# A change to a kernel

A Trainium2 kernel in raw Bass. Each change is traced through the code before it is run; then its result is given, and at the end why.

## The inputs

From the reference program:

~~~python
D_MODEL = 1024
BATCH = 1
SEQ = 256
DEPTH = 1
DEC_BATCH = 1
DEC_SEQ = 512
PAST_LEN = 128
MIX_WIDTH = D_MODEL
HG_HEADS = 4
HG_KEY_DIM = 128
HG_VAL_DIM = (MIX_WIDTH // 2) // HG_HEADS
HG_FWIDTH = HG_HEADS * HG_KEY_DIM
HG_WIDTH = HG_HEADS * HG_VAL_DIM
HG_CHUNK = 64
DA_HEADS = 4
DA_QK_DIM = 64
DA_VAL_DIM = 2 * DA_QK_DIM
DA_QK_WIDTH = DA_HEADS * 2 * DA_QK_DIM
DA_WIDTH = DA_HEADS * DA_VAL_DIM
ROT_DIM = DA_QK_DIM // 4
ROPE_THETA = 500000.0
Q_BLOCK = 128
N_EXPERTS = 16
CAPACITY_FACTOR = 2
D_FF = 2816
NORM_EPS = 1e-6
IN_WIDTHS = (HG_FWIDTH, HG_FWIDTH, HG_FWIDTH, HG_WIDTH, HG_WIDTH, DA_QK_WIDTH, DA_QK_WIDTH, DA_WIDTH)
IN_WIDTH = HG_FWIDTH * 3 + HG_WIDTH * 2 + DA_QK_WIDTH * 2 + DA_WIDTH
kernel_name = "hymba_hgrn2_diffattn_ec_moe_encoder"
_drawn_inputs = setup_inputs
def setup_inputs(seed: int = 0) -> dict:
    key = jax.random.key(seed)
    ks = jax.random.split(key, 20)
    def nrm(k, shape, scale):
        return jax.random.normal(k, shape, jnp.float32) * scale
    def gain(k, shape):
        return 1.0 + 0.02 * jax.random.normal(k, shape, jnp.float32)
    return {
        "x_prompt": nrm(ks[0], (BATCH, SEQ, D_MODEL), 1.0),
        "x_sample": nrm(ks[1], (DEC_BATCH, DEC_SEQ, D_MODEL), 1.0),
        "norm1_w": gain(ks[2], (DEPTH, D_MODEL)),
        "w_in": nrm(ks[3], (DEPTH, D_MODEL, IN_WIDTH), D_MODEL ** -0.5),
        "hg_lb_fwd": nrm(ks[4], (DEPTH + 1, HG_FWIDTH), 0.1),
        "hg_lb_bwd": nrm(ks[5], (DEPTH + 1, HG_FWIDTH), 0.1),
        "hg_norm_w": gain(ks[6], (DEPTH, HG_VAL_DIM)),
        "q_norm_w": gain(ks[7], (DEPTH, DA_QK_DIM)),
        "k_norm_w": gain(ks[8], (DEPTH, DA_QK_DIM)),
        "lambda_q1": nrm(ks[9], (DEPTH, DA_QK_DIM), 0.1),
        "lambda_k1": nrm(ks[10], (DEPTH, DA_QK_DIM), 0.1),
        "lambda_q2": nrm(ks[11], (DEPTH, DA_QK_DIM), 0.1),
        "lambda_k2": nrm(ks[12], (DEPTH, DA_QK_DIM), 0.1),
        "subln_w": gain(ks[13], (DEPTH, DA_VAL_DIM)),
        "w_out": nrm(ks[14], (DEPTH, MIX_WIDTH, D_MODEL), MIX_WIDTH ** -0.5),
        "norm2_w": gain(ks[15], (DEPTH, D_MODEL)),
        "router_w": nrm(ks[16], (DEPTH, D_MODEL, N_EXPERTS), D_MODEL ** -0.5),
        "w1": nrm(ks[17], (DEPTH, N_EXPERTS, D_MODEL, D_FF), D_MODEL ** -0.5),
        "w3": nrm(ks[18], (DEPTH, N_EXPERTS, D_MODEL, D_FF), D_MODEL ** -0.5),
        "w2": nrm(ks[19], (DEPTH, N_EXPERTS, D_FF, D_MODEL), D_FF ** -0.5),
    }
def setup_inputs(seed=0):
    import zlib
    import numpy as np
    out = dict(_drawn_inputs(seed))
    spreads = {}
    factors = {'hg_lb_fwd': 8.0,
     'hg_lb_bwd': 8.0,
     'hg_norm_w': 4.407,
     'q_norm_w': 3.783,
     'k_norm_w': 4.399,
     'lambda_q1': 5.688,
     'lambda_k1': 8.0,
     'subln_w': 3.867,
     'norm2_w': 4.108,
     'lambda_q2': 7.163,
     'lambda_k2': 8.0}
    for name, (base, spread) in spreads.items():
        noise = np.random.default_rng([zlib.crc32(name.encode()), seed]).standard_normal(out[name].shape)
        drawn = base * np.exp(spread * noise) if base else spread * noise
        out[name] = __import__('jax').numpy.asarray(drawn.astype(out[name].dtype))
    for name, factor in factors.items():
        out[name] = (out[name] * factor).astype(out[name].dtype)
    return out
~~~

## The kernel

This version passes the check below. Parts that the changes do not touch are left out, as marked.

~~~python
from contextlib import ExitStack
import numpy as np
import concourse.bass as bass
from concourse import mybir
F32 = mybir.dt.float32
F32R = mybir.dt.float32r
U32 = mybir.dt.uint32
U8 = mybir.dt.uint8
ALU = mybir.AluOpType
ACT = mybir.ActivationFunctionType
AX = mybir.AxisListType
P = 128
D = 1024
KT = D // P
PROMPT, SAMPLE = 256, 512
T = PROMPT + SAMPLE
TILES = T // P
PROMPT_TILES = PROMPT // P
FIRST_TILE = [0, 0, 2, 2, 2, 2]
KEY_TILES = [2, 2, 4, 4, 4, 4]
HEADS = 4
HW = HEADS * P
EPS = 1e-6
QK_DIM = 64
LAM_INIT = 0.2
HC = 256
PIECES = 8 * HW // HC
FM_PIECES = 3 * HW // HC
FM_UNITS = 3 * HEADS
TM_UNITS = (PIECES - FM_PIECES) * TILES
LEVELS = [64, 32, 16, 8, 4, 2, 1]
NL = len(LEVELS)
PER_HEAD = 1 + NL
LUS = HEADS * PER_HEAD
LAG = 3
LU_AT = [LAG + i * (TM_UNITS - LAG) // LUS for i in range(LUS)]
STAGES = 4
STATE_UNITS = [(0, 0), (1, 1), (0, 2), (1, 5), (0, 3), (1, 4), (0, 4), (1, 3)]
ATT_UNITS = TILES * HEADS
WO_AT = TILES + 1
NORM_AT = ATT_UNITS
PROBS = 3
EXPERTS = 16
FF = 2816
FT = FF // P
CAP_P, CAP_S = 2 * PROMPT // EXPERTS, 2 * SAMPLE // EXPERTS
SLOTS = CAP_P + CAP_S
FC = 352
NFC = FF // FC
W2_KT = [3, 3, 3, 3, 3, 3, 2, 2]
W2_AT = [sum(W2_KT[:j]) for j in range(len(W2_KT))]
CHUNKS = 2 * NFC + len(W2_KT)
RING = 6
SPLIT = 3
EARLY = 2
CHUNK = 3 * D
TILES_AFTER = [FC * (c + 1) // P for c in range(NFC)]
T_PER_EXPERT = NFC + 2
def build(nc, x, norm1, w_in, lbf, lbb, hgw, qw, kw, lams, subw, w_out, norm2, rw, w1, w3, w2,
          ident_d, masks_d, cos_d, sin_d, out, tm_d, xt_d):
    perm = ExitStack()
    def sb(stack, name, shape, dt=F32, side="left"):
        return stack.enter_context(nc.sbuf_tensor(name, shape, dt, side=side))
    def sem(name):
        return perm.enter_context(nc.semaphore(name))
    ident = sb(perm, "ident", [P, P])
# ... lines 67 to 74 left out
    lb_raw = sb(perm, "lb_raw", [P, 2, 2, HEADS])
    lb_max = sb(perm, "lb_max", [P, 2, HEADS])
    lb = sb(perm, "lb", [P, 2, HEADS])
    one_minus_lb = sb(perm, "one_minus_lb", [P, 2, HEADS])
    token = sb(perm, "token", [SLOTS, EXPERTS], U32)
    gates = sb(perm, "gates", [SLOTS, EXPERTS])
    stat1 = sb(perm, "stat1", [P, TILES])
    rstd1 = sb(perm, "rstd1", [P, TILES])
# ... lines 83 to 97 left out
    x_in = sb(first, "x_in", [P, TILES, D])
    x_scaled = sb(first, "x_scaled", [P, TILES, D])
    norm1_bc = sb(first, "norm1_bc", [P, D])
# ... lines 101 to 113 left out
    before = ExitStack()
# ... lines 115 to 122 left out
    xh = sb(right, "x_high", [P, KT, T], F32R, "right")
    xlo = sb(right, "x_low", [P, KT, T], F32R, "right")
# ... lines 125 to 170 left out
    hid_l = sb(moe, "hid_low", [P, FT, SLOTS], F32R)
    xe = sb(moe, "xe", [SLOTS, D])
    xeh = sb(moe, "xe_high", [P, KT, SLOTS], F32R)
    xel = sb(moe, "xe_low", [P, KT, SLOTS], F32R)
    y_sb = sb(moe, "y_rows", [SLOTS, D])
    ch = [sb(moe, f"chunk_high{i}", [P, CHUNK], F32R) for i in range(SPLIT)]
    cl = [sb(moe, f"chunk_low{i}", [P, CHUNK], F32R) for i in range(SPLIT)]
    pair = [perm.enter_context(nc.psum_tensor(f"pair{i}", [P, 1024], F32)) for i in range(4)]
    PA, PB, PC, PD = pair
    consts_in = sem("consts_in")
    lb_in = sem("lb_in")
    masks_in = sem("masks_in")
    masks_done = sem("masks_done")
    norm2_in = sem("norm2_in")
    x_tile_in = [sem(f"x_tile_in{i}") for i in range(TILES)]
    w_in_sem = [sem(f"w_piece_in{i}") for i in range(2)]
    setup_v = sem("setup_v")
    setup_a = sem("setup_a")
    x_sq = sem("x_sq")
    x_std = sem("x_std")
    x_rstd = sem("x_rstd")
    xs_ready = sem("xs_ready")
    x_t = sem("x_t")
    xh_done = sem("xh_done")
    xl_done = sem("xl_done")
    wh_done = sem("w_high_done")
# ... lines 197 to 281 left out
    silu_done = sem("silu_done")
    hid_done = sem("hid_done")
    t_mm = sem("t_mm")
    th_done = sem("t_high_done")
    tl_done = sem("t_low_done")
    xe_in = sem("xe_in")
    y_ev = sem("y_evacuated")
    y_out = sem("y_scattered")
    y_free = sem("y_rows_free")
    NCONST = 9
    def tile(t):
        return slice(t * P, (t + 1) * P)
    def level_of(i):
        h, j = divmod(i, PER_HEAD)
        return (h, None) if j == 0 else (h, j - 1)
    def levels_to(i):
        return i + 1 - (i // PER_HEAD + 1)
    def split_slot_free(hc):
        old = hc - 2
        return (fm_mm, 2 * old + 2) if old < FM_PIECES else (tm_mm, TILES * (old - FM_PIECES + 1))
    def scores_of(a):
        return pair[a % 2]
    def logits_bank(t):
        return PA[0:EXPERTS, (t % 2) * 512:(t % 2) * 512 + P]
    def chunk_view(buf, c):
        if c < 2 * NFC:
            return buf[:, 0:KT * FC].rearrange("p (k n) -> p k n", k=KT)
        k = W2_KT[c - 2 * NFC]
        return buf[:, 0:k * D].rearrange("p (k n) -> p k n", k=k)
    def chunk_size(c):
        return KT * FC if c < 2 * NFC else W2_KT[c - 2 * NFC] * D
    def load_chunk(sp, e, c, ahead=0):
        if c < 2 * NFC:
            w, c0 = (w1, w3)[c % 2], c // 2 * FC
            src = w.rearrange("e d n -> (e d) n")[bass.ds(e * D + ahead * D, D), c0:c0 + FC]
        else:
            j = c - 2 * NFC
            src = w2.rearrange("e f n -> (e f) n")[bass.ds(e * FF + (ahead * FF + W2_AT[j] * P), W2_KT[j] * P), :]
        src = src.rearrange("(k p) n -> p k n", p=P)
        sp.dma_start(chunk_view(ring[c % RING], c), src).then_inc(raw_in[c % RING], 16)
    block = perm.enter_context(nc.Block())
    @block.sync
    def _(sp):
        with nc.allow_non_contiguous_dma(reason="small constants in a transposed layout"):
            sp.dma_start(ident[:, :], ident_d).then_inc(consts_in, 16)
            for t in range(TILES):
                sp.dma_start(x_in[:, t, :], x[tile(t), :]).then_inc(x_tile_in[t], 16)
                if t == 0:
                    sp.dma_start(norm1_bc[:, :], norm1.partition_broadcast(P)).then_inc(consts_in, 16)
            for hc in range(2):
                sp.dma_start(raw_w[hc][:, :, :],
                             w_in[:, hc * HC:(hc + 1) * HC].rearrange("(k p) n -> p k n", p=P)).then_inc(w_in_sem[hc], 16)
            for i, d_lb in enumerate((lbf, lbb)):
                for r in range(2):
                    sp.dma_start(lb_raw[:, i, r, :], d_lb[r, :].rearrange("(h k) -> k h", k=P)).then_inc(lb_in, 16)
            for i, w in enumerate((hgw, subw)):
                sp.dma_start(norm_w[:, i, :], w.partition_broadcast(P)).then_inc(consts_in, 16)
            for i, w in enumerate((qw, kw)):
                sp.dma_start(qk_w[:, i, :], w.partition_broadcast(P)).then_inc(consts_in, 16)
            sp.dma_start(cos[:, :, :], cos_d).then_inc(consts_in, 16)
            sp.dma_start(sin[:, :, :], sin_d).then_inc(consts_in, 16)
            sp.dma_start(lam4[:, :, :], lams.partition_broadcast(P)).then_inc(consts_in, 16)
            sp.wait_ge(x_t, TILES)
            sp.dma_start(masks_f[:, :, :], masks_d).then_inc(masks_in, 16)
            for hc in range(PIECES):
                if hc + 2 < PIECES:
                    sp.wait_ge(wl_done, hc + 1)
                    c0 = (hc + 2) * HC
                    sp.dma_start(raw_w[hc % 2][:, :, :],
                                 w_in[:, c0:c0 + HC].rearrange("(k p) n -> p k n", p=P)).then_inc(w_in_sem[hc % 2], 16)
                if hc >= FM_PIECES:
                    for t in range(TILES):
# ... lines 354 to 376 left out
            sp.wait_ge(o_red, TILES)
            sp.dma_start(norm2_bc[:, :], norm2.partition_broadcast(P)).then_inc(norm2_in, 16)
            sp.dma_start(rw_sb[:, :, :], rw.rearrange("(k p) e -> p k e", p=P)).then_inc(norm2_in, 16)
            for t in range(TILES):
# ... lines 381 to 401 left out
            for c in range(EARLY, CHUNKS - RING):
                sp.wait_ge(cl_done, (EXPERTS - 1) * CHUNKS + c + 1)
                load_chunk(sp, EXPERTS - 1, c + RING)
    @block.tensor
    def _(pe):
        def split_mm(dst, a_high, a_low, b_high, b_low, first, last):
            pe.matmul(dst, a_high, b_high, start=first, stop=False)
            pe.matmul(dst, a_high, b_low, start=False, stop=False)
            return pe.matmul(dst, a_low, b_high, start=False, stop=last)
        pe.wait_ge(consts_in, 16 * NCONST)
        for t in range(TILES):
            pe.wait_ge(xs_ready, t + 1)
            if t >= 2:
                pe.wait_ge(xl_done, t - 1)
            for k in range(KT):
                mm = pe.transpose(pair[2 + t % 2][:, tile(k)], x_scaled[:, t, tile(k)], ident[:, :])
            mm.then_inc(x_t, 1)
        pe.wait_ge(xl_done, TILES)
        for u in range(FM_UNITS):
            hc = u // 2
            if u % 2 == 0:
                pe.wait_ge(wl_done, hc + 1)
            if u >= 2:
                if u - 2 < HEADS:
                    pe.wait_ge(q_done, u - 1)
                else:
                    pe.wait_ge(fm_act, u - 1)
            dst = pair[u % 2]
            cols = slice((u % 2) * P, (u % 2 + 1) * P)
            for k in range(KT):
                for d0, d1, x0, x1 in ((0, SAMPLE, PROMPT, T), (512, 512 + PROMPT, 0, PROMPT)):
                    mm = split_mm(dst[:, d0:d1], wh[hc % 2][:, k, cols], wl[hc % 2][:, k, cols],
                                  xh[:, k, x0:x1], xlo[:, k, x0:x1], k == 0, k == KT - 1)
            mm.then_inc(fm_mm, 1)
        def token_major(n):
            hc, t = FM_PIECES + n // TILES, n % TILES
            if t == 0:
                pe.wait_ge(wl_done, hc + 1)
            if n >= 2:
                pe.wait_ge(tm_ev, n - 1)
            dst = PC[:, (n % 2) * 512:(n % 2) * 512 + HC]
            for k in range(KT):
                mm = split_mm(dst, xh[:, k, tile(t)], xlo[:, k, tile(t)], wh[hc % 2][:, k, :],
                              wl[hc % 2][:, k, :], k == 0, k == KT - 1)
            mm.then_inc(tm_mm, 1)
# ... lines 447 to 471 left out
        def updates(w):
            d, t = STATE_UNITS[w]
            pe.wait_ge(kd_ev, w + 1)
            if w == 0:
                pe.wait_ge(v_in, 16)
            if w >= 2:
                pe.wait_ge(s_done, w - 1)
            for h in range(HEADS):
                mm = pe.matmul(PD[:, (w % 2) * 512 + h * P:(w % 2) * 512 + (h + 1) * P],
                               kdec_tm[w % 2][:, tile(h)], v_tm[:, t, tile(h)], start=True, stop=True)
            mm.then_inc(u_mm, 1)
# ... lines 483 to 517 left out
        def transpose_probs(a):
            t, h = divmod(a, HEADS)
            pe.wait_ge(pd_rdy, a + 1)
            if a < 2:
                pe.wait_ge(kd_ev, len(STATE_UNITS))
            else:
                pe.wait_ge(pt_ev, a - 1)
            for k in range(KEY_TILES[t]):
                mm = pe.transpose(PC[:, (a % 2) * 512 + k * P:(a % 2) * 512 + (k + 1) * P],
                                  probs[a % PROBS][:, 0, tile(k)], ident[:, :])
            mm.then_inc(pt_mm, 1)
        def values(a):
            t, h = divmod(a, HEADS)
            pe.wait_ge(pt_ev, a + 1)
            if a == 0:
                pe.wait_ge(av_in, 16)
                pe.wait_ge(s_done, len(STATE_UNITS))
            if h == 0 and t >= 1:
                pe.wait_ge(ao_ev, t)
            for k in range(KEY_TILES[t]):
                mm = pe.matmul(PD[:, tile(h)], probs_t[a % 2][:, tile(k)],
                               av[:, FIRST_TILE[t] + k, tile(h)], start=k == 0, stop=k == KEY_TILES[t] - 1)
            mm.then_inc(pv_mm, 1)
# ... lines 541 to 565 left out
        def transpose_mix(t):
            pe.wait_ge(mix_rdy, t + 1)
            if t == 0:
                pe.wait_ge(pt_ev, ATT_UNITS)
            if t == 1:
                pe.wait_ge(ao_ev, TILES)
            if t >= 2:
                pe.wait_ge(mtl_done, t - 1)
            for k in range(KT):
                mm = pe.transpose(pair[2 + t % 2][:, tile(k)], mixed[:, t, tile(k)], ident[:, :])
            mm.then_inc(mt_mm, 1)
# ... lines 577 to 596 left out
        for t in range(TILES + 2):
# ... lines 598 to 612 left out
            if t >= 2:
                pe.wait_ge(lg_ev, t - 1)
                pe.transpose(PB[:, 512 + (t - 2) * EXPERTS:512 + (t - 1) * EXPERTS], lg_t[:, tile(t - 2)],
                             ident[0:EXPERTS, 0:EXPERTS]).then_inc(lg_done, 1)
        pe.wait_ge(rt_v, 8)
        for j in range(4):
# ... lines 619 to 621 left out
        pe.transpose(PC[0:SLOTS, 0:48], slot_token[:, :], ident[0:48, 0:48])
        pe.transpose(PC[0:SLOTS, 64:112], slot_gate[:, :], ident[0:48, 0:48]).then_inc(rt_t, 1)
        H1, H3 = (PA[:, 0:512], PA[:, 512:1024]), (PB[:, 0:512], PB[:, 512:1024])
        TB = (PC[:, 0:512], PC[:, 512:1024])
        def transpose_rows(j, value):
            if j == 0:
                pe.wait_ge(xe_in, value)
            for k in range(4):
                mm = pe.transpose(TB[j][:, k * SLOTS:(k + 1) * SLOTS], xe[:, tile(4 * j + k)],
                                  ident[0:SLOTS, 0:SLOTS])
            mm.then_inc(t_mm, 1)
# ... lines 633 to 636 left out
            def hid_tiles(fc):
                return range(TILES_AFTER[fc - 1] if fc else 0, TILES_AFTER[fc])
# ... lines 639 to 679 left out
            expert(e, False)
        expert(EXPERTS - 1, True)
    @block.scalar
    def _(act):
        def high_part(hc):
            act.wait_ge(w_in_sem[hc % 2], 16 * (hc // 2 + 1))
            if hc >= 2:
                act.wait_ge(*split_slot_free(hc))
            act.activation(wh[hc % 2][:, :, :], raw_w[hc % 2][:, :, :], ACT.Copy).then_inc(wh_done, 1)
        for t in range(TILES):
            act.wait_ge(x_tile_in[t], 16)
            if t >= 2:
                act.wait_ge(x_sq, t - 1)
            act.activation(pair[t % 2][:, :], x_in[:, t, :], ACT.Square, accum_out=stat1[:, t:t + 1]).then_inc(x_sq, 1)
        act.wait_ge(setup_v, 1)
        act.activation(rstd1[:, :], stat1[:, :], ACT.Sqrt).then_inc(x_std, 1)
        high_part(0)
        for t in range(TILES):
            act.wait_ge(x_t, t + 1)
            act.activation(xh[:, :, tile(t)], pair[2 + t % 2][:, :].rearrange("p (k n) -> p k n", k=KT),
                           ACT.Copy).then_inc(xh_done, 1)
        high_part(1)
        act.wait_ge(setup_v, 6)
        act.activation(lam_s[:, :], lam_s[:, :], ACT.Exp).then_inc(setup_a, 1)
        act.activation(lb_raw[:, :, :, :], lb_raw[:, :, :, :], ACT.Exp).then_inc(setup_a, 1)
        for u in range(FM_UNITS):
            if u % 2 == 0 and u >= 2:
                high_part(u // 2 + 1)
            act.wait_ge(fm_mm, u + 1)
            if u < HEADS:
                if u >= 2:
                    act.wait_ge(q_done, u - 1)
# ... lines 712 to 714 left out
            if u == 0:
                act.wait_ge(x_t, TILES)
            act.activation(dst[:, PROMPT:T], pair[u % 2][:, 0:SAMPLE], ACT.Sigmoid)
            act.activation(dst[:, 0:PROMPT], pair[u % 2][:, 512:512 + PROMPT], ACT.Sigmoid).then_inc(fm_act, 1)
        high_part(FM_PIECES + 1)
        for hd in range(8):
            act.wait_ge(k_done, hd + 1)
            act.activation(gate[:, hd, :], gate[:, hd, :], ACT.Ln).then_inc(ln_done, 1)
        def evacuate_projection(n):
# ... lines 724 to 728 left out
            normed = 4 <= piece < 8
            ins = act.activation(stage[n % STAGES][:, :], src, ACT.Copy).then_inc(stage_full, 1)
            if normed:
                m = n - 4 * TILES
                if m >= 2:
                    act.wait_ge(sq_used, m - 1)
                act.activation(sq[m % 2][:, :], src, ACT.Square).then_inc(sq_full, 1)
                act.wait_ge(sq_full, m + 1)
            act.wait_ge(stage_full, n + 1)
            act.sem_inc(tm_ev, 1)
        def decays(h, d):
            hd = d * 4 + h
            if h >= 1:
                act.wait_ge(fac, 4 * h)
            for t in range(TILES):
                act.activation(e2[d][:, tile(t)], gate[:, hd, tile(t)], ACT.Exp,
                               bias=btot[:, hd, t:t + 1], scale=-1.0).then_inc(e2_done, 1)
            act.wait_ge(e2_done, TILES * (2 * h + d + 1))
            act.activation(gate[:, hd, :], gate[:, hd, :], ACT.Exp).then_inc(e_done, 1)
# ... lines 748 to 764 left out
        act.wait_ge(qk_v, 1)
        act.activation(qk_rstd[:, :, :], qk_ss[:, :, :], ACT.Sqrt).then_inc(qk_std, 1)
        for w in range(len(STATE_UNITS)):
            act.wait_ge(kd_t, w + 1)
            if w >= 2:
                act.wait_ge(u_mm, w - 1)
            act.activation(kdec_tm[w % 2][:, :], PC[:, (w % 2) * 512:(w % 2 + 1) * 512], ACT.Copy).then_inc(kd_ev, 1)
            if w < TILES:
                act.wait_ge(qk_t, w + 1)
                act.activation(qt[:, :, tile(w)], pair[w % 2][:, 0:512].rearrange("p (h n) -> p h n", h=HEADS), ACT.Copy)
                act.activation(kt_[:, :, tile(w)], pair[w % 2][:, 512:1024].rearrange("p (h n) -> p h n", h=HEADS),
                               ACT.Copy).then_inc(qk_ev, 1)
        def evac_probs(a):
            n = KEY_TILES[a // HEADS] * P
            act.wait_ge(pt_mm, a + 1)
            if a >= 2:
                act.wait_ge(pv_mm, a - 1)
            act.activation(probs_t[a % 2][:, 0:n], PC[:, (a % 2) * 512:(a % 2) * 512 + n], ACT.Copy).then_inc(pt_ev, 1)
        def w_out_high(k):
            act.wait_ge(wo_in[k % 2], 16 * (k // 2 + 1))
            act.activation(woh[:, k, :], wo_raw[k % 2][:, :], ACT.Copy).then_inc(woh_done, 1)
        def gate_silu(t):
            act.wait_ge(hg_in[t % 2], 16 * (t // 2 + 1))
            act.activation(hg[t % 2][:, :], hg[t % 2][:, :], ACT.Silu).then_inc(hg_act, 1)
        for a in range(ATT_UNITS + 4):
# ... lines 790 to 801 left out
            if a < TILES:
                act.wait_ge(go_mm, a + 1)
                act.activation(mixed[:, a, 0:512], PD[:, 512:1024], ACT.Copy).then_inc(go_ev, 1)
            if (a - WO_AT) % 2 == 0 and 0 <= (a - WO_AT) // 2 < KT:
                w_out_high((a - WO_AT) // 2)
# ... lines 807 to 809 left out
            if a >= HEADS + 3 and (a - 3) % HEADS == 0:
                t = (a - 3) // HEADS - 1
                act.wait_ge(pv_mm, HEADS * (t + 1))
                act.activation(mixed[:, t, 512:1024], PD[:, 0:512], ACT.Copy).then_inc(ao_ev, 1)
                if t >= 1:
                    act.wait_ge(o_red, t)
                act.wait_ge(ao_ev, t + 1)
                act.wait_ge(go_ev, t + 1)
                act.activation(sq_o[:, :], mixed[:, t, :], ACT.Square).then_inc(o_sq, 1)
            if a == NORM_AT:
                act.wait_ge(o_v, 1)
                act.activation(head_rstd[:, 0:4, :], head_ss[:, 0:4, :], ACT.Sqrt).then_inc(o_std, 1)
        act.wait_ge(o_v, 3)
        act.activation(head_rstd[:, 4:6, :], head_ss[:, 4:6, :], ACT.Sqrt).then_inc(o_std, 1)
        def mix_high(t):
            act.wait_ge(mt_mm, t + 1)
            if t >= 2:
                act.wait_ge(wo_mm, t - 1)
            act.activation(mth[t % 2][:, :, :], pair[2 + t % 2][:, :].rearrange("p (k n) -> p k n", k=KT),
                           ACT.Copy).then_inc(mth_done, 1)
        mix_high(0)
        for t in range(TILES):
# ... lines 832 to 835 left out
            act.wait_ge(h_done, t + 1)
            act.activation(pair[t % 2][:, :], mixed[:, t, :], ACT.Square, accum_out=stat2[:, t:t + 1]).then_inc(h_sq, 1)
            if t == 4:
                act.wait_ge(h_v, 1)
                act.activation(rstd2[:, 0:4], stat2[:, 0:4], ACT.Sqrt).then_inc(h_std, 1)
        def logits(t):
            act.wait_ge(lg_mm, t + 1)
            act.activation(lg_t[:, tile(t)], logits_bank(t), ACT.Copy).then_inc(lg_ev, 1)
        for t in range(TILES):
            if t == 2:
                act.wait_ge(h_v, 3)
                act.activation(rstd2[:, 4:6], stat2[:, 4:6], ACT.Sqrt).then_inc(h_std, 1)
            act.wait_ge(xtt_mm, t + 1)
            if t >= 2:
                act.wait_ge(lg_mm, t - 1)
            act.activation(xtt[t % 2][:, :, :], pair[2 + t % 2][:, :].rearrange("p (k n) -> p k n", k=KT),
                           ACT.Copy).then_inc(xtt_ev, 1)
            if t >= 1:
                logits(t - 1)
# ... lines 855 to 858 left out
        TB = (PC[:, 0:512], PC[:, 512:1024])
        def rows_high(j, value):
            act.wait_ge(t_mm, value)
            act.activation(xeh[:, 4 * j:4 * j + 4, :], TB[j][:, 0:4 * SLOTS].rearrange("p (k n) -> p k n", k=4),
                           ACT.Copy).then_inc(th_done, 1)
        def chunk_high(e, c):
            act.wait_ge(raw_in[c % RING], e * (16 * CHUNKS // RING) + 16 * (c // RING + 1))
            act.wait_ge(used, e * CHUNKS + (c + 1))
            n = chunk_size(c % CHUNKS)
            act.activation(ch[c % SPLIT][:, 0:n], ring[c % RING][:, 0:n], ACT.Copy).then_inc(ch_done, 1)
        def expert(e, last):
            for cc in range(2, CHUNKS + 2):
# ... lines 871 to 877 left out
                if c >= 2 and c % 2 == 0 and c // 2 - 1 < NFC:
# ... lines 879 to 881 left out
                    act.activation(hid_h[:, k0:k1, :],
                                   TB[fc % 2][:, 0:(k1 - k0) * SLOTS].rearrange("p (k n) -> p k n", k=k1 - k0),
                                   ACT.Copy).then_inc(th_done, 1)
                if not last and c in (2 * NFC + 2, 2 * NFC + 3):
                    j = c - 2 * NFC - 2
# ... lines 887 to 900 left out
        with act.Fori(0, EXPERTS - 1) as e:
            expert(e, False)
        expert(EXPERTS - 1, True)
    @block.vector
    def _(dve):
        def low_part(hc):
            dve.wait_ge(wh_done, hc + 1)
            dve.tensor_tensor(wl[hc % 2][:, :, :], raw_w[hc % 2][:, :, :], wh[hc % 2][:, :, :].bitcast(F32),
                              ALU.subtract).then_inc(wl_done, 1)
        dve.wait_ge(x_sq, TILES)
        dve.tensor_scalar(stat1[:, :], stat1[:, :], 1.0 / D, EPS, ALU.mult, ALU.add).then_inc(setup_v, 1)
        dve.wait_ge(x_std, 1)
        dve.reciprocal(rstd1[:, :], rstd1[:, :]).then_inc(x_rstd, 1)
        dve.wait_ge(x_rstd, 1)
        dve.wait_ge(consts_in, 16 * NCONST)
        for t in range(TILES):
            dve.scalar_tensor_tensor(out=x_scaled[:, t, :], in0=x_in[:, t, :], scalar=rstd1[:, t:t + 1],
                                     in1=norm1_bc[:, :], op0=ALU.mult, op1=ALU.mult).then_inc(xs_ready, 1)
        low_part(0)
        for i in range(2):
            dve.tensor_tensor(lam_p[:, i, :], lam4[:, 2 * i, :], lam4[:, 2 * i + 1, :], ALU.mult).then_inc(setup_v, 1)
        dve.wait_ge(lb_in, 64)
        dve.tensor_tensor(lb_max[:, :, :], lb_raw[:, :, 0, :], lb_raw[:, :, 1, :], ALU.max).then_inc(setup_v, 1)
        dve.wait_ge(setup_v, 4)
        dve.tensor_reduce(lam_s[:, :], lam_p[:, :, :], AX.X, ALU.add).then_inc(setup_v, 1)
        for r in range(2):
            ins = dve.tensor_tensor(lb_raw[:, :, r, :], lb_raw[:, :, r, :], lb_max[:, :, :], ALU.subtract)
        ins.then_inc(setup_v, 1)
        for t in range(TILES):
            dve.wait_ge(xh_done, t + 1)
            dve.tensor_tensor(xlo[:, :, tile(t)], pair[2 + t % 2][:, :].rearrange("p (k n) -> p k n", k=KT),
                              xh[:, :, tile(t)].bitcast(F32), ALU.subtract).then_inc(xl_done, 1)
        low_part(1)
        dve.wait_ge(setup_a, 2)
        dve.tensor_tensor(neg_lam[:, :], lam_s[:, 1:2], lam_s[:, 0:1], ALU.subtract).then_inc(setup_v, 1)
        dve.tensor_tensor(lb_max[:, :, :], lb_raw[:, :, 0, :], lb_raw[:, :, 1, :], ALU.add).then_inc(setup_v, 1)
        dve.wait_ge(setup_v, 8)
        dve.tensor_scalar(neg_lam[:, :], neg_lam[:, :], -LAM_INIT, None, ALU.add).then_inc(setup_v, 1)
        dve.reciprocal(lb_max[:, :, :], lb_max[:, :, :]).then_inc(setup_v, 1)
        dve.tensor_scalar(norm_w[:, 1, :], norm_w[:, 1, :], 1.0 - LAM_INIT, None, ALU.mult).then_inc(setup_v, 1)
        dve.wait_ge(setup_v, 11)
        dve.tensor_tensor(lb[:, :, :], lb_raw[:, :, 0, :], lb_max[:, :, :], ALU.mult).then_inc(setup_v, 1)
        dve.wait_ge(setup_v, 12)
        dve.tensor_scalar(one_minus_lb[:, :, :], lb[:, :, :], -1.0, 1.0, ALU.mult, ALU.add).then_inc(setup_v, 1)
        dve.wait_ge(setup_v, 13)
        dve.wait_ge(x_t, TILES)
        for u in range(FM_UNITS):
            if u % 2 == 0 and u >= 2:
                low_part(u // 2 + 1)
            dve.wait_ge(fm_act, u + 1)
            if u < HEADS:
                for d0, d1, p0 in ((PROMPT, T, 0), (0, PROMPT, 512)):
                    ins = dve.scalar_tensor_tensor(out=q_fm[:, u, d0:d1], in0=pair[u % 2][:, p0:p0 + d1 - d0],
                                                   scalar=float(P) ** -0.5, in1=e2[u % 2][:, d0:d1],
                                                   op0=ALU.mult, op1=ALU.mult)
                ins.then_inc(q_done, 1)
            else:
                hd = u - HEADS
                d, h = divmod(hd, HEADS)
                dve.tensor_scalar(gate[:, hd, :], gate[:, hd, :], one_minus_lb[:, d, h:h + 1], lb[:, d, h:h + 1],
                                  ALU.mult, ALU.add).then_inc(f_done, 1)
                dve.wait_ge(f_done, hd + 1)
                dve.tensor_scalar(keys[:, hd, :], gate[:, hd, :], -1.0, 1.0, ALU.mult, ALU.add).then_inc(k_done, 1)
        low_part(FM_PIECES + 1)
        dve.memset(restart[:, :], 1.0).then_inc(scan_v, 1)
# ... lines 966 to 970 left out
        for hd in range(8):
            dve.wait_ge(ln_done, hd + 1)
            dst = gate[:, hd, :] if hd < 4 else lev_tmp[:, :]
            if hd > 4:
                dve.wait_ge(scan_v, done)
            dve.tensor_tensor_scan(dst, restart[:, :], gate[:, hd, :], 0.0, ALU.mult, ALU.add).then_inc(scan_v, 1)
            done += 1
            dve.wait_ge(scan_v, done)
# ... lines 979 to 981 left out
            if hd >= 4:
                dve.tensor_tensor(gate[:, hd, :], lev_tmp[:, :], gate[:, hd, :], ALU.subtract).then_inc(scan_v, 1)
                done += 1
        done += 2
# ... lines 986 to 988 left out
        def halves(a, m):
            v = a.rearrange("p (b s m) -> p b s m", s=2, m=m)
            return v[:, :, 0, :], v[:, :, 1, :]
        def level_buffer(i):
            m = LEVELS[level_of(i)[1]]
            lv = xl[(levels_to(i) - 1) % 3]
            return m, lv, halves(lv[:, 0, :], m), halves(lv[:, 1, :], m)
        def subtract(i):
            h, level = level_of(i)
            if level is None:
# ... lines 999 to 1009 left out
        def multiply(i):
            h, level = level_of(i)
            if level is None:
                return
            m, lv, (key0, key1), _ = level_buffer(i)
            dve.wait_ge(x_exp, levels_to(i))
            dve.tensor_tensor(key0, key0, halves(keys[:, h, :], m)[0], ALU.mult)
            dve.tensor_tensor(key1, key1, halves(keys[:, 4 + h, :], m)[1], ALU.mult)
            dve.tensor_tensor(lv[:, 1, :], lv[:, 1, :], q_fm[:, h, :], ALU.mult).then_inc(x_rdy, 1)
# ... lines 1019 to 1032 left out
        def projection_squares(n):
            m = n - 4 * TILES
            piece, t = divmod(m, TILES)
            dve.wait_ge(sq_full, m + 1)
            dve.tensor_reduce(qk_ss[:, t, piece * 4:piece * 4 + 4],
                              sq[m % 2][:, :].rearrange("p (g n) -> p g n", n=QK_DIM), AX.X, ALU.add).then_inc(sq_used, 1)
        dve.wait_ge(masks_in, 16)
        dve.tensor_copy(masks[:, :, :], masks_f[:, :, :]).then_inc(masks_done, 1)
# ... lines 1041 to 1052 left out
        dve.wait_ge(sq_used, 4 * TILES)
        dve.tensor_scalar(qk_ss[:, :, :], qk_ss[:, :, :], 1.0 / QK_DIM, EPS, ALU.mult, ALU.add).then_inc(qk_v, 1)
        dve.wait_ge(qk_std, 1)
        dve.reciprocal(qk_rstd[:, :, :], qk_rstd[:, :, :]).then_inc(qk_v, 1)
        def state(w):
            d, t = STATE_UNITS[w]
# ... lines 1059 to 1096 left out
        def score_max(a):
            n = KEY_TILES[a // HEADS] * P
            dve.wait_ge(sc_mm, a + 1)
            dve.tensor_reduce(neg_max[:, a, :], scores_of(a)[:, :].rearrange("p (c n) -> p c n", c=2)[:, :, 0:n],
                              AX.X, ALU.max, negate=True).then_inc(mx_v, 1)
            dve.wait_ge(mx_v, a + 1)
            dve.tensor_scalar(neg_max[:, a, :], neg_max[:, a, :], QK_DIM ** -0.5, None, ALU.mult).then_inc(mx_done, 1)
        def difference(a):
            n = KEY_TILES[a // HEADS] * P
            dve.wait_ge(ex_done, a + 1)
            dve.reciprocal(exp_r[:, a, :], exp_sum[:, a, :]).then_inc(pd_v, 1)
            dve.wait_ge(pd_v, 3 * a + 1)
            dve.tensor_tensor(exp_r[:, a, 1:2], exp_r[:, a, 1:2], neg_lam[:, :], ALU.mult).then_inc(pd_v, 1)
            dve.tensor_scalar(probs[a % PROBS][:, 0, 0:n], probs[a % PROBS][:, 0, 0:n], exp_r[:, a, 0:1], None, ALU.mult).then_inc(pd_v, 1)
            dve.wait_ge(pd_v, 3 * a + 3)
            dve.scalar_tensor_tensor(out=probs[a % PROBS][:, 0, 0:n], in0=probs[a % PROBS][:, 1, 0:n], scalar=exp_r[:, a, 1:2],
                                     in1=probs[a % PROBS][:, 0, 0:n], op0=ALU.mult, op1=ALU.add).then_inc(pd_rdy, 1)
        def mean_squares(tiles, red):
            dve.wait_ge(o_red, red)
            dve.tensor_scalar(head_ss[:, tiles, :], head_ss[:, tiles, :], 1.0 / P, EPS, ALU.mult, ALU.add).then_inc(o_v, 1)
        def reciprocal_std(tiles, group):
            dve.wait_ge(o_std, group + 1)
            dve.reciprocal(head_rstd[:, tiles, :], head_rstd[:, tiles, :]).then_inc(o_v, 1)
            dve.wait_ge(o_v, 2 * group + 2)
        def mix(t):
            o = mixed[:, t, :].rearrange("p (g n) -> p g n", n=P)
            o4 = mixed[:, t, :].rearrange("p (s g n) -> p s g n", s=2, n=P)
            dve.tensor_tensor(o, o, head_rstd[:, t, :].unsqueeze(2).to_broadcast([P, 8, P]), ALU.mult).then_inc(mix_v, 1)
            dve.wait_ge(mix_v, 2 * t + 1)
            dve.tensor_tensor(o4, o4, norm_w[:, :, :].unsqueeze(2).to_broadcast([P, 2, 4, P]), ALU.mult).then_inc(mix_v, 1)
            dve.wait_ge(mix_v, 2 * t + 2)
            dve.wait_ge(hg_act, t + 1)
            dve.tensor_tensor(mixed[:, t, 0:512], mixed[:, t, 0:512], hg[t % 2][:, :], ALU.mult).then_inc(mix_rdy, 1)
        def mix_low(t):
            dve.wait_ge(mth_done, t + 1)
            dve.tensor_tensor(mtl[t % 2][:, :, :], pair[2 + t % 2][:, :].rearrange("p (k n) -> p k n", k=KT),
                              mth[t % 2][:, :, :].bitcast(F32), ALU.subtract).then_inc(mtl_done, 1)
# ... lines 1134 to 1224 left out
        TB = (PC[:, 0:512], PC[:, 512:1024])
        def rows_low(j, value):
            dve.wait_ge(th_done, value)
            dve.tensor_tensor(xel[:, 4 * j:4 * j + 4, :], TB[j][:, 0:4 * SLOTS].rearrange("p (k n) -> p k n", k=4),
                              xeh[:, 4 * j:4 * j + 4, :].bitcast(F32), ALU.subtract).then_inc(tl_done, 1)
        def chunk_low(e, c):
            n = chunk_size(c % CHUNKS)
            dve.wait_ge(ch_done, e * CHUNKS + (c + 1))
            dve.tensor_tensor(cl[c % SPLIT][:, 0:n], ring[c % RING][:, 0:n], ch[c % SPLIT][:, 0:n].bitcast(F32),
                              ALU.subtract).then_inc(cl_done, 1)
# ... lines 1235 to 1264 left out
    def _(pool):
        for h in range(HEADS):
            pool.wait_ge(lu_mm, PER_HEAD * (h + 1))
            for d in range(2):
                hd = d * 4 + h
                pool.wait_ge(e_done, 2 * h + d + 1)
                k_factor = e2[0][:, :] if d == 0 else gate[:, hd, :]
                q_factor = gate[:, hd, :] if d == 0 else e2[1][:, :]
                pool.tensor_tensor(keys[:, hd, :], keys[:, hd, :], k_factor, ALU.mult).then_inc(fac, 1)
                pool.wait_ge(fac, 4 * h + 2 * d + 1)
                pool.tensor_tensor(gate[:, hd, :], q_fm[:, h, :], q_factor, ALU.mult).then_inc(fac, 1)
        def gather(e):
            pool.indirect_dma_start(out=xe[:, :], out_offset=None, in_=xt_d,
                                    in_offset=bass.IndirectOffsetOnAxis(ap=token[:, e:e + 1], axis=0),
                                    bounds_check=T - 1).then_inc(xe_in, 16)
        for c in range(EARLY):
            n = chunk_size(c)
            pool.wait_ge(ch_done, c + 1)
            pool.tensor_tensor(cl[c][:, 0:n], ring[c][:, 0:n], ch[c][:, 0:n].bitcast(F32), ALU.subtract).then_inc(early_low, 1)
        pool.wait_ge(route_done, 2)
        pool.sem_inc(y_free, 1)
        pool.wait_ge(xt_out, 16 * TILES)
        gather(0)
        for e in range(EXPERTS):
            if e + 1 < EXPERTS:
                pool.wait_ge(t_mm, e * T_PER_EXPERT + 2)
                gather(e + 1)
            pool.wait_ge(y_ev, e + 2)
            pool.indirect_dma_start(out=out, out_offset=bass.IndirectOffsetOnAxis(ap=token[:, e:e + 1], axis=0),
                                    in_=y_sb[:, :], in_offset=None, bounds_check=T - 1,
                                    compute_op=ALU.add).then_inc(y_out, 16)
            pool.wait_ge(y_out, 16 * (e + 1))
            pool.sem_inc(y_free, 1)
    moe.close()
    perm.close()
def constants():
    ident = np.eye(P, dtype=np.float32)
    j, i = np.arange(P)[:, None], np.arange(P)[None, :]
    masks = np.zeros((P, NL, P), np.float32)
    for l, m in enumerate(LEVELS):
        masks[:, l, :] = (j // (2 * m) == i // (2 * m)) & (j // m != i // m)
    half = QK_DIM // 8
    inv_freq = (1.0 / (500000.0 ** (np.arange(0, 2 * half, 2, dtype=np.float32) / (2 * half)))).astype(np.float32)
    position = np.concatenate([np.arange(PROMPT), np.arange(SAMPLE)]).astype(np.float32)
    angle = (position[:, None] * inv_freq[None, :]).reshape(TILES, P, half).transpose(1, 0, 2)
    return ident, masks, np.ascontiguousarray(np.cos(angle)), np.ascontiguousarray(np.sin(angle))
def kernel(**inputs):
# ... lines 1312 to 1314 left out
    ident, masks, cos, sin = constants()
# ... lines 1316 to 1327 left out
    aps = [nc.dram_tensor(n, a.shape, mybir.dt.from_np(a.dtype), kind="ExternalInput").ap() for n, a in arrays.items()]
    flat = {"norm1", "hgw", "qw", "kw", "subw", "norm2"}
    aps = [ap[0, :] if n in flat else ap[0] if n == "lams" else ap for n, ap in zip(arrays, aps)]
    out = nc.dram_tensor("y", (T, D), F32, kind="ExternalOutput").ap()
    tm_d = nc.dram_tensor("projected", (T, 5 * HW), F32).ap()
    xt_d = nc.dram_tensor("moe_rows", (T, D), F32).ap()
# ... lines 1334 to 1337 left out
~~~

## The check

Each version is built for the chip and then run in the instruction-level simulator with its race detector on. The run must end, and the outputs must be finite and agree with the reference within bounds. A version can fail by a data race, a semaphore race, a deadlock, NaN or inf, wrong values, a read of memory that it has not written, or a refusal by the build. The simulator fills memory that was never written with NaN and refuses most reads of bytes that still belong to an earlier tile. The race detector takes semaphore waits and drains, with what follows from them, as order. Queue order serves between TensorE's matmuls and transposes, except in the row-tile case below; on another engine it does not order a compute instruction's write after an earlier compute instruction's read, whatever the distance. It also counts as data races, when nothing orders them, two engines on one PSUM bank and 32-partition quadrant, reads included; two matmuls from different row tiles of one tiling mode into one bank and quadrant; and two Pool instructions in which different Q7 cores both read or both write the same 16 partitions, the cores being counted from each operand's start partition. A wait on an engine's compute instruction covers its earlier compute instructions. Most reads of SBUF or PSUM bytes last written under another tensor's name are refused, padding included.

## Change 1, to the kernel above

~~~diff
--- before.py
+++ after.py
@@ -26,6 +26,8 @@
 HC = 256
 PIECES = 8 * HW // HC
 FM_PIECES = 3 * HW // HC
+ORDER = [2, 3, 4, 5, 0, 1]
+SAMPLE_TILES = 4
 FM_UNITS = 3 * HEADS
 TM_UNITS = (PIECES - FM_PIECES) * TILES
 LEVELS = [64, 32, 16, 8, 4, 2, 1]
@@ -177,6 +179,8 @@
     cl = [sb(moe, f"chunk_low{i}", [P, CHUNK], F32R) for i in range(SPLIT)]
     pair = [perm.enter_context(nc.psum_tensor(f"pair{i}", [P, 1024], F32)) for i in range(4)]
     PA, PB, PC, PD = pair
+    ident_in = sem("ident_in")
+    norm1_in = sem("norm1_in")
     consts_in = sem("consts_in")
     lb_in = sem("lb_in")
     masks_in = sem("masks_in")
@@ -184,6 +188,8 @@
     norm2_in = sem("norm2_in")
     x_tile_in = [sem(f"x_tile_in{i}") for i in range(TILES)]
     w_in_sem = [sem(f"w_piece_in{i}") for i in range(2)]
+    table_in = sem("table_input")
+    x_mean = sem("x_mean_squares")
     setup_v = sem("setup_v")
     setup_a = sem("setup_a")
     x_sq = sem("x_sq")
@@ -288,7 +294,7 @@
     y_ev = sem("y_evacuated")
     y_out = sem("y_scattered")
     y_free = sem("y_rows_free")
-    NCONST = 9
+    NCONST = 7
     def tile(t):
         return slice(t * P, (t + 1) * P)
     def level_of(i):
@@ -323,17 +329,14 @@
     @block.sync
     def _(sp):
         with nc.allow_non_contiguous_dma(reason="small constants in a transposed layout"):
-            sp.dma_start(ident[:, :], ident_d).then_inc(consts_in, 16)
-            for t in range(TILES):
+            for i, t in enumerate(ORDER):
                 sp.dma_start(x_in[:, t, :], x[tile(t), :]).then_inc(x_tile_in[t], 16)
-                if t == 0:
-                    sp.dma_start(norm1_bc[:, :], norm1.partition_broadcast(P)).then_inc(consts_in, 16)
+                if i == 1:
+                    sp.dma_start(ident[:, :], ident_d).then_inc(ident_in, 16)
+                    sp.dma_start(norm1_bc[:, :], norm1.partition_broadcast(P)).then_inc(norm1_in, 16)
             for hc in range(2):
                 sp.dma_start(raw_w[hc][:, :, :],
                              w_in[:, hc * HC:(hc + 1) * HC].rearrange("(k p) n -> p k n", p=P)).then_inc(w_in_sem[hc], 16)
-            for i, d_lb in enumerate((lbf, lbb)):
-                for r in range(2):
-                    sp.dma_start(lb_raw[:, i, r, :], d_lb[r, :].rearrange("(h k) -> k h", k=P)).then_inc(lb_in, 16)
             for i, w in enumerate((hgw, subw)):
                 sp.dma_start(norm_w[:, i, :], w.partition_broadcast(P)).then_inc(consts_in, 16)
             for i, w in enumerate((qw, kw)):
@@ -341,6 +344,9 @@
             sp.dma_start(cos[:, :, :], cos_d).then_inc(consts_in, 16)
             sp.dma_start(sin[:, :, :], sin_d).then_inc(consts_in, 16)
             sp.dma_start(lam4[:, :, :], lams.partition_broadcast(P)).then_inc(consts_in, 16)
+            for i, d_lb in enumerate((lbf, lbb)):
+                for r in range(2):
+                    sp.dma_start(lb_raw[:, i, r, :], d_lb[r, :].rearrange("(h k) -> k h", k=P)).then_inc(lb_in, 16)
             sp.wait_ge(x_t, TILES)
             sp.dma_start(masks_f[:, :, :], masks_d).then_inc(masks_in, 16)
             for hc in range(PIECES):
@@ -408,15 +414,14 @@
             pe.matmul(dst, a_high, b_high, start=first, stop=False)
             pe.matmul(dst, a_high, b_low, start=False, stop=False)
             return pe.matmul(dst, a_low, b_high, start=False, stop=last)
-        pe.wait_ge(consts_in, 16 * NCONST)
-        for t in range(TILES):
-            pe.wait_ge(xs_ready, t + 1)
-            if t >= 2:
-                pe.wait_ge(xl_done, t - 1)
+        pe.wait_ge(ident_in, 16)
+        for i, t in enumerate(ORDER):
+            pe.wait_ge(xs_ready, i + 1)
+            if i >= 2:
+                pe.wait_ge(xl_done, i - 1)
             for k in range(KT):
-                mm = pe.transpose(pair[2 + t % 2][:, tile(k)], x_scaled[:, t, tile(k)], ident[:, :])
+                mm = pe.transpose(pair[2 + i % 2][:, tile(k)], x_scaled[:, t, tile(k)], ident[:, :])
             mm.then_inc(x_t, 1)
-        pe.wait_ge(xl_done, TILES)
         for u in range(FM_UNITS):
             hc = u // 2
             if u % 2 == 0:
@@ -428,8 +433,10 @@
                     pe.wait_ge(fm_act, u - 1)
             dst = pair[u % 2]
             cols = slice((u % 2) * P, (u % 2 + 1) * P)
-            for k in range(KT):
-                for d0, d1, x0, x1 in ((0, SAMPLE, PROMPT, T), (512, 512 + PROMPT, 0, PROMPT)):
+            for d0, d1, x0, x1, tiles in ((0, SAMPLE, PROMPT, T, SAMPLE_TILES), (512, 512 + PROMPT, 0, PROMPT, TILES)):
+                if u == 0:
+                    pe.wait_ge(xl_done, tiles)
+                for k in range(KT):
                     mm = split_mm(dst[:, d0:d1], wh[hc % 2][:, k, cols], wl[hc % 2][:, k, cols],
                                   xh[:, k, x0:x1], xlo[:, k, x0:x1], k == 0, k == KT - 1)
             mm.then_inc(fm_mm, 1)
@@ -686,20 +693,30 @@
             if hc >= 2:
                 act.wait_ge(*split_slot_free(hc))
             act.activation(wh[hc % 2][:, :, :], raw_w[hc % 2][:, :, :], ACT.Copy).then_inc(wh_done, 1)
-        for t in range(TILES):
+        def squares(i):
+            t = ORDER[i]
             act.wait_ge(x_tile_in[t], 16)
-            if t >= 2:
-                act.wait_ge(x_sq, t - 1)
-            act.activation(pair[t % 2][:, :], x_in[:, t, :], ACT.Square, accum_out=stat1[:, t:t + 1]).then_inc(x_sq, 1)
-        act.wait_ge(setup_v, 1)
-        act.activation(rstd1[:, :], stat1[:, :], ACT.Sqrt).then_inc(x_std, 1)
+            act.activation(x_scaled[:, t, :], x_in[:, t, :], ACT.Square, accum_out=stat1[:, i:i + 1]).then_inc(x_sq, 1)
+        def std(g):
+            act.wait_ge(x_mean, g + 1)
+            act.activation(rstd1[:, 2 * g:2 * g + 2], stat1[:, 2 * g:2 * g + 2], ACT.Sqrt).then_inc(x_std, 1)
+        def x_high(i):
+            act.wait_ge(x_t, i + 1)
+            act.activation(xh[:, :, tile(ORDER[i])], pair[2 + i % 2][:, :].rearrange("p (k n) -> p k n", k=KT),
+                           ACT.Copy).then_inc(xh_done, 1)
+        act.wait_ge(table_in, 1)
+        act.activation(rstd1[:, :], rstd1[:, :], ACT.Sqrt)
+        for g in range(3):
+            squares(2 * g)
+            squares(2 * g + 1)
+            std(g)
+        x_high(0)
+        x_high(1)
         high_part(0)
-        for t in range(TILES):
-            act.wait_ge(x_t, t + 1)
-            act.activation(xh[:, :, tile(t)], pair[2 + t % 2][:, :].rearrange("p (k n) -> p k n", k=KT),
-                           ACT.Copy).then_inc(xh_done, 1)
+        for i in range(2, TILES):
+            x_high(i)
         high_part(1)
-        act.wait_ge(setup_v, 6)
+        act.wait_ge(setup_v, 5)
         act.activation(lam_s[:, :], lam_s[:, :], ACT.Exp).then_inc(setup_a, 1)
         act.activation(lb_raw[:, :, :, :], lb_raw[:, :, :, :], ACT.Exp).then_inc(setup_a, 1)
         for u in range(FM_UNITS):
@@ -907,42 +924,62 @@
             dve.wait_ge(wh_done, hc + 1)
             dve.tensor_tensor(wl[hc % 2][:, :, :], raw_w[hc % 2][:, :, :], wh[hc % 2][:, :, :].bitcast(F32),
                               ALU.subtract).then_inc(wl_done, 1)
-        dve.wait_ge(x_sq, TILES)
-        dve.tensor_scalar(stat1[:, :], stat1[:, :], 1.0 / D, EPS, ALU.mult, ALU.add).then_inc(setup_v, 1)
-        dve.wait_ge(x_std, 1)
-        dve.reciprocal(rstd1[:, :], rstd1[:, :]).then_inc(x_rstd, 1)
-        dve.wait_ge(x_rstd, 1)
+        def mean_and_rstd(g):
+            two = slice(2 * g, 2 * g + 2)
+            dve.wait_ge(x_sq, 2 * g + 2)
+            dve.tensor_scalar(stat1[:, two], stat1[:, two], 1.0 / D, EPS, ALU.mult, ALU.add).then_inc(x_mean, 1)
+            dve.wait_ge(x_std, g + 1)
+            dve.reciprocal(rstd1[:, two], rstd1[:, two]).then_inc(x_rstd, 1)
+            dve.wait_ge(x_rstd, g + 1)
+        def scale(i):
+            t = ORDER[i]
+            dve.scalar_tensor_tensor(out=x_scaled[:, t, :], in0=x_in[:, t, :], scalar=rstd1[:, i:i + 1],
+                                     in1=norm1_bc[:, :], op0=ALU.mult, op1=ALU.mult).then_inc(xs_ready, 1)
+        def x_low(i):
+            dve.wait_ge(xh_done, i + 1)
+            dve.tensor_tensor(xlo[:, :, tile(ORDER[i])], pair[2 + i % 2][:, :].rearrange("p (k n) -> p k n", k=KT),
+                              xh[:, :, tile(ORDER[i])].bitcast(F32), ALU.subtract).then_inc(xl_done, 1)
+        dve.memset(rstd1[:, :], 1.0).then_inc(table_in, 1)
+        mean_and_rstd(0)
+        dve.wait_ge(norm1_in, 16)
+        scale(0)
+        scale(1)
+        mean_and_rstd(1)
+        scale(2)
+        scale(3)
+        mean_and_rstd(2)
+        scale(4)
+        x_low(0)
+        scale(5)
+        x_low(1)
+        x_low(2)
+        x_low(3)
+        low_part(0)
+        x_low(4)
+        x_low(5)
+        low_part(1)
         dve.wait_ge(consts_in, 16 * NCONST)
-        for t in range(TILES):
-            dve.scalar_tensor_tensor(out=x_scaled[:, t, :], in0=x_in[:, t, :], scalar=rstd1[:, t:t + 1],
-                                     in1=norm1_bc[:, :], op0=ALU.mult, op1=ALU.mult).then_inc(xs_ready, 1)
-        low_part(0)
         for i in range(2):
             dve.tensor_tensor(lam_p[:, i, :], lam4[:, 2 * i, :], lam4[:, 2 * i + 1, :], ALU.mult).then_inc(setup_v, 1)
         dve.wait_ge(lb_in, 64)
         dve.tensor_tensor(lb_max[:, :, :], lb_raw[:, :, 0, :], lb_raw[:, :, 1, :], ALU.max).then_inc(setup_v, 1)
-        dve.wait_ge(setup_v, 4)
+        dve.wait_ge(setup_v, 3)
         dve.tensor_reduce(lam_s[:, :], lam_p[:, :, :], AX.X, ALU.add).then_inc(setup_v, 1)
         for r in range(2):
             ins = dve.tensor_tensor(lb_raw[:, :, r, :], lb_raw[:, :, r, :], lb_max[:, :, :], ALU.subtract)
         ins.then_inc(setup_v, 1)
-        for t in range(TILES):
-            dve.wait_ge(xh_done, t + 1)
-            dve.tensor_tensor(xlo[:, :, tile(t)], pair[2 + t % 2][:, :].rearrange("p (k n) -> p k n", k=KT),
-                              xh[:, :, tile(t)].bitcast(F32), ALU.subtract).then_inc(xl_done, 1)
-        low_part(1)
         dve.wait_ge(setup_a, 2)
         dve.tensor_tensor(neg_lam[:, :], lam_s[:, 1:2], lam_s[:, 0:1], ALU.subtract).then_inc(setup_v, 1)
         dve.tensor_tensor(lb_max[:, :, :], lb_raw[:, :, 0, :], lb_raw[:, :, 1, :], ALU.add).then_inc(setup_v, 1)
-        dve.wait_ge(setup_v, 8)
+        dve.wait_ge(setup_v, 7)
         dve.tensor_scalar(neg_lam[:, :], neg_lam[:, :], -LAM_INIT, None, ALU.add).then_inc(setup_v, 1)
         dve.reciprocal(lb_max[:, :, :], lb_max[:, :, :]).then_inc(setup_v, 1)
         dve.tensor_scalar(norm_w[:, 1, :], norm_w[:, 1, :], 1.0 - LAM_INIT, None, ALU.mult).then_inc(setup_v, 1)
+        dve.wait_ge(setup_v, 10)
+        dve.tensor_tensor(lb[:, :, :], lb_raw[:, :, 0, :], lb_max[:, :, :], ALU.mult).then_inc(setup_v, 1)
         dve.wait_ge(setup_v, 11)
-        dve.tensor_tensor(lb[:, :, :], lb_raw[:, :, 0, :], lb_max[:, :, :], ALU.mult).then_inc(setup_v, 1)
+        dve.tensor_scalar(one_minus_lb[:, :, :], lb[:, :, :], -1.0, 1.0, ALU.mult, ALU.add).then_inc(setup_v, 1)
         dve.wait_ge(setup_v, 12)
-        dve.tensor_scalar(one_minus_lb[:, :, :], lb[:, :, :], -1.0, 1.0, ALU.mult, ALU.add).then_inc(setup_v, 1)
-        dve.wait_ge(setup_v, 13)
         dve.wait_ge(x_t, TILES)
         for u in range(FM_UNITS):
             if u % 2 == 0 and u >= 2:
~~~

### Trace

1. Hunks in order.
 - New constants `ORDER = [2, 3, 4, 5, 0, 1]` and `SAMPLE_TILES = 4`.
 - New semaphores `ident_in`, `norm1_in`, `table_in`, `x_mean`; `NCONST` goes 9 to 7.
 - SP: x tiles load in `ORDER`; `ident` and `norm1_bc` get their own semaphores; the four `lb_raw` loads move after `lam4`.
 - PE: the transposes walk `ORDER`, with banks from position `i`. The `xl_done` wait moves into unit 0, and the feature-major loop is nested half-outside, k-inside.
 - ACT: squares write `x_scaled` instead of pairs 0 and 1. Statistics use column `i`, std runs in three groups, and a dummy Sqrt on `rstd1` is added. `x_high` calls surround `high_part(0)`, and the `setup_v` wait becomes 5.
 - DVE: a memset of `rstd1`, grouped mean and reciprocal, interleaved `scale`, `x_low` and `low_part`, constants work after `low_part(1)`, and `setup_v` values shifted by one.

2. Constant counts. On `consts_in` there remain norm_w twice, qk_w twice, cos, sin and lam4: seven, equal to `NCONST = 7`. DVE waits 112 before reading lam4. PE's printed constant read is `ident`, covered by `pe.wait_ge(ident_in, 16)`. `norm1_bc` is read by `scale`, after `dve.wait_ge(norm1_in, 16)`. All `lb_raw` readers sit behind `dve.wait_ge(lb_in, 64)`, the full total of four DMAs. The Trainium skill (DMA: Bandwidth & Descriptors) says only the full increment shows that data landed, and each wait here asks for the full total.

3. Does the dummy Sqrt race on `rstd1`? DVE's memset increments `table_in`, and ACT waits 1, so the bytes are written before the read. The Sqrt reads and writes all six columns with no increment. `std(0)` then writes columns 0:2 on ACT, and queue order is not enough. Its chain is `act.wait_ge(x_mean, 1)`, from DVE's tensor_scalar behind `dve.wait_ge(x_sq, 2)`, from `squares(1)`, which is later on ACT than the dummy. A wait on an engine's compute instruction covers its earlier compute instructions, so the dummy is complete. DVE's reciprocal follows `x_std`, and `scale` follows `x_rstd >= g + 1`. Groups 1 and 2 touch columns 2:4 and 4:6 with the same chain.

4. Is `stat1` ordered? `squares(0)` writes column 0 and `squares(1)` column 1. DVE rewrites 0:2 after `x_sq >= 2`, ACT reads 0:2 after `x_mean >= 1`. Meanwhile `squares(2)` writes only column 2. For g=2, `x_sq >= 6`, columns 4:6. `scale(i)` takes `rstd1[:, i:i + 1]` with `t = ORDER[i]`, the pairing `squares(i)` made. No mixed indices.

5. `x_scaled` as the square's output. ACT writes tile `ORDER[i]`; DVE overwrites it in `scale(i)`. `scale(0)` and `scale(1)` follow `x_sq >= 2`, `scale(2)` and `scale(3)` follow 4, the last two follow 6. So each square is finished before its overwrite. PE reads the tile after `xs_ready >= i + 1`, whose increment is the scaled write. DVE's read of `x_in` inherits the DMA order through ACT's `x_tile_in[t]` wait. Could `x_scaled` overlap something live earlier now? Raw weights were already loading while `x_scaled` was live in the old code, and the old chain for them had no order behind the scaled reads; the later reuses stay behind `x_t >= TILES`.

6. Deadlock walk.
 - ACT: dummy, squares 0 and 1, std(0) needs x_mean 1. DVE gives it after x_sq 2, then waits x_std 1, which std(0) gives.
 - The same holds for groups 1 and 2, because DVE calls `mean_and_rstd(2)` before `x_low(0)`, and ACT calls std(2) before `x_high(0)`.
 - `x_high(0)` needs x_t 1, from xs_ready 1. `x_low(0)` needs xh_done 1. Then `scale(5)`, `x_low(1)`.
 - ACT does `high_part(0)`, needing only the weight DMA, then `x_high(2)`: PE position 2 needs xs_ready 3 and xl_done 1. `x_low(2)` follows xh_done 3.
 - Position 3 needs xl_done 2; `x_high(3)`, `x_low(3)` follow. Then `low_part(0)` needs wh_done 1, already issued.
 - Position 4 needs xs_ready 5 and xl_done 3; position 5 needs xs_ready 6 and xl_done 4. `x_high(4)`, `x_high(5)`, `high_part(1)` proceed, so `x_low(4)`, `x_low(5)` and `low_part(1)` do.
 - SP's masks load waits x_t 6, which is reached. No cycle appears.

7. PSUM in the transpose phase. Position i uses `pair[2 + i % 2]` on PE, ACT and DVE alike. ACT reads after x_t, DVE after `xh_done >= i + 1`, so the two readers do not meet in one bank. PE rewrites at i=2 after xl_done 1, and at i=5 after xl_done 4, which is `x_low(3)`, the same pair. Pairs 0 and 1 now have no user before unit 0.

8. Unit 0. First trip: bank 0 of pair 0, x columns 256:768, tiles 2 to 5, which are positions 0 to 3. `pe.wait_ge(xl_done, 4)` covers `x_low(0..3)`, and each of those followed the matching `xh_done`. Second trip: columns 0:256, tiles 0 and 1, positions 4 and 5, behind `xl_done >= 6`. Later units inherit that. The split weights come from `wl_done >= 1`. DVE and ACT may still read pairs 2 and 3 while PE writes pair 0: different banks. Before PC or PD are reused, PE has passed xl_done 6.

9. Does the new nesting break accumulation? The halves are bank 0 (512 columns) and bank 1 (256 columns) of the pair. The PSUM page of the Trainium skill says a first matmul clears bits over its own 2 KiB bank only. Each group starts at k=0, ends at k=7, and has 24 matmuls in the same order as before. The last `mm` is in the second half, and PE matmuls complete in program order, so `fm_mm` covers both.

10. `setup_v` counts: lam_p gives 1 and 2, lb_max 3, reduce 4, subtract 5, neg_lam 6, sum 7, then 8, 9, 10, lb 11, one_minus_lb 12. Waits are 3, ACT 5, 7, 10, 11, 12; all match. `lb_max` is overwritten after `setup_a >= 2`, which follows setup_v 5 and thus the subtracts that read it. ACT's Exp runs after `high_part(1)`, before its unit loop, so DVE's `setup_a` wait is met.

11. Storage reuse after this phase. ACT's first writes sit behind `act.wait_ge(x_t, TILES)`, DVE's behind `dve.wait_ge(x_t, TILES)`, SP's masks behind the same. x_t 6 follows xs_ready 6, hence all six scales, all squares and all reads of `norm1_bc`. The allocation lines and lines 712 to 714 are left out, so exact overlaps stay unseen; the covered set includes every new access to those tensors.

12. Legality. Square to SBUF with an accumulator, Sqrt on [P, 6] and [P, 2] slices, and an fp32 memset are ordinary operands, and DVE's two SBUF inputs start at partition 0. Four more semaphores are added; the Trainium skill gives 256 per core, and the full list is partly left out. The printed file suggests fewer than the 256 on the core, of which some are reserved.

13. Weighing. No fault was met. The riskiest new access is the unincremented dummy Sqrt on `rstd1` against `std(0)`, closed by `dve.wait_ge(x_sq, 2 * g + 2)` feeding `x_mean`. Next is unit 0's early start, closed by `pe.wait_ge(xl_done, tiles)`. What remains is the risk in unseen lines, mainly allocation. The forecast is a pass.

Verdict before the run: it passes the check (chance of passing: 90 in 100).

### Result

The version passed the check. It also gave the right result on a Trainium2 chip.

## Why change 1 passed

A near version deadlocked:

~~~text
DeadlockException: Deadlock detected!
simulate(): machine quiescent with 45 timeline(s) still parked — deadlock:
  core 0 I-5326: parked on SemWait { wait: SyncWait { sync_type: semaphore, id: 116, ant_name: Some("x_mean_squares"), wait_mode: sem_ge_imm, wait_value: Some(3), wait_reg: None }, receive_overhead_ns: 8 }
  core 0 I-554: parked on SemWait { wait: SyncWait { sync_type: semaphore, id: 125, ant_name: Some("xl_done"), wait_mode: sem_ge_imm, wait_value: Some(1), wait_reg: None }, receive_overhead_ns: 29 }
[cut]
~~~

From that version to this one:

~~~diff
--- before.py
+++ after.py
@@ -712,6 +712,7 @@
             std(g)
         x_high(0)
+        x_high(1)
         high_part(0)
-        for i in range(1, TILES):
+        for i in range(2, TILES):
             x_high(i)
         high_part(1)
@@ -946,11 +947,11 @@
         mean_and_rstd(1)
         scale(2)
-        x_low(0)
         scale(3)
-        x_low(1)
         mean_and_rstd(2)
         scale(4)
+        x_low(0)
+        scale(5)
+        x_low(1)
         x_low(2)
-        scale(5)
         x_low(3)
         low_part(0)
~~~

The new schedule could most easily have broken in how ACT and DVE interleave. ACT runs `squares` and `std(g)` for all three groups before `x_high(0)`, so no `xh_done` exists until `std(2)` has passed `act.wait_ge(x_mean, g + 1)` with value 3. DVE supplies that third increment inside `mean_and_rstd(2)`. The passing version calls it before `x_low(0)`, whose `dve.wait_ge(xh_done, i + 1)` needs ACT to be past `std(2)`.

The near version has `x_low(0)` between `scale(2)` and `scale(3)`, ahead of `mean_and_rstd(2)`. DVE then waits for `xh_done` 1, while ACT waits for `x_mean_squares` 3. The message prints that wait and one for `xl_done` 1, which fits PE at position 2 (`pe.wait_ge(xl_done, i - 1)`). DVE's own wait is not in the printed part; it follows from the code.

The move of `x_low(0)` and `x_low(1)` below `mean_and_rstd(2)` breaks the cycle. Moving `x_high(1)` ahead of `high_part(0)` does not bear on it. The deciding rule comes from the code: each engine's block issues in order, and a wait holds everything behind it. The pass is shown by the simulator run and, separately, by the right result on the chip.

The trace in hindsight. Step 6 decided it: it names the order that matters, `mean_and_rstd(2)` before `x_low(0)` on DVE and `std(2)` before `x_high(0)` on ACT, and walks all six positions without a cycle. Recounted, the values hold: seven `consts_in` loads make 112, `setup_v` ends at 12, unit 0 waits for `xl_done` 4 and then 6, and each half takes 24 matmuls. Step 13 ranked the dummy Sqrt as riskiest, though the near version failed at the order of step 6. Steps 5 and 11 rested on left-out allocation lines and step 12 on an estimate of the semaphore count; the pass settles those doubts for this version.

To carry over. When a change splits a phase into groups and interleaves two engines' queues, list each engine's waits in issue order and check that every increment one engine awaits is issued before its partner's first wait on something behind that point; here the last `x_mean` increment must precede the first `xh_done` wait.
